# A change to a kernel

A Trainium2 kernel in raw Bass. Each change is traced through the code before it is run; then its result is given, and at the end why.

## The inputs

From the reference program:

~~~python
D_MODEL = 1024
BATCH = 1
SEQ = 512
DEPTH = 1
ATTN_WIDTH = 512
N_HEADS = 8
HEAD_DIM = 64
N_KV_GROUPS = 2
HEADS_PER_GROUP = N_HEADS // N_KV_GROUPS
KV_WIDTH = N_KV_GROUPS * HEAD_DIM
CMP_LEN = 32
CMP_STRIDE = 16
CMP_HIDDEN = 256
SEL_BLOCK = 64
SEL_TOPN = 16
WINDOW = 512
Q_BLOCK = 64
N_BRANCH = 3
ROPE_THETA = 10000.0
SSM_WIDTH = D_MODEL - ATTN_WIDTH
SSM_GROUP = 16
SSM_GROUPS = SSM_WIDTH // SSM_GROUP
SSM_STATE = 64
SSM_CHUNK = 128
DT_MIN = 1e-3
DT_MAX = 1e-1
EPS = 1e-6
IN_WIDTH = ATTN_WIDTH + 6 * KV_WIDTH + ATTN_WIDTH + N_BRANCH * N_HEADS + 2 * SSM_WIDTH
DEPTH_2 = 2
GRID_W = 64
NA_HEADS = 8
NA_HEAD_DIM = 64
NA_WIDTH = NA_HEADS * NA_HEAD_DIM
NA_WIN_R = 8
NA_WIN_C = 16
DA_HEADS = 4
DA_HEAD_DIM = 64
DA_V_DIM = 2 * DA_HEAD_DIM
DA_WIDTH = DA_HEADS * DA_V_DIM
MIX_WIDTH = NA_WIDTH + DA_WIDTH
IN_COLS = 4 * NA_WIDTH + 4 * DA_WIDTH
Q_BLOCK_2 = 128
T5_BUCKETS = 32
T5_MAX_EXACT = 8
T5_MAX_DIST = 128
NORM_EPS = 1e-6
SUBLN_EPS = 1e-5
def setup_inputs(seed=0):
    out = dict(first_inputs(seed))
    for name, value in second_inputs(seed + 1).items():
        if name != "x":
            out[name + "_2"] = value
    return out
def setup_inputs(seed=0):
    import zlib
    import numpy as np
    out = dict(_drawn_inputs(seed))
    spreads = {}
    factors = {'b_ada': 8.0,
     'norm_g': 8.0,
     'q_norm_g': 8.0,
     'k_cmp_norm_g': 8.0,
     'k_slc_norm_g': 8.0,
     'k_win_norm_g': 8.0,
     'cmp_pos_k': 8.0,
     'cmp_pos_v': 5.947,
     'cmp_w1_k': 3.843,
     'cmp_w2_k': 3.819,
     'ssm_a_re': 64.0,
     'ssm_a_im': 51.968,
     'ssm_log_dt': 64.0,
     'ssm_b_re': 64.0,
     'ssm_b_im': 64.0,
     'ssm_c_re': 64.0,
     'ssm_c_im': 60.88,
     'glu_b': 8.0,
     'norm_g_2': 6.3,
     'na_rpb_2': 7.061,
     'lambda_q2_2': 3.301,
     'subln_g_2': 8.0,
     'final_g_2': 28.415}
    for name, (base, spread) in spreads.items():
        noise = np.random.default_rng([zlib.crc32(name.encode()), seed]).standard_normal(out[name].shape)
        drawn = base * np.exp(spread * noise) if base else spread * noise
        out[name] = __import__('jax').numpy.asarray(drawn.astype(out[name].dtype))
    for name, factor in factors.items():
        out[name] = (out[name] * factor).astype(out[name].dtype)
    return out
~~~

## The kernel

This version passes the check below. Parts that the changes do not touch are left out, as marked.

~~~python
import math
from contextlib import ExitStack
import numpy as np
import concourse.bass as bass
from concourse import mybir
T = 512
D = 1024
P = 128
NT = T // P
KD = D // P
AW = 512
NH, HD, NG = 8, 64, 2
CL, CS, NCMP = 32, 16, 32
SG, SC, SN = 32, 16, 64
GP = SG // 2
LC = 8
NCH = T // LC
# ... lines 18 to 23 left out
SLOTS = 2
ARENA = 23664
UNIT = 1024
# ... lines 27 to 29 left out
GELU_A, GELU_B = math.sqrt(2.0 / math.pi), 0.044715
COLS = {}
# ... lines 32 to 39 left out
N_COLS = _lay(COLS, [("a_re", GP), ("a_im", GP), ("log_dt", GP), ("c", KD), ("norm_g", KD), ("b_ada", 2 * KD),
                     ("pos_k", 16), ("pos_v", 16), ("ssm_d", 4), ("glu_b", 4),
                     ("b_re", GP * SC), ("b_im", GP * SC), ("c_re", GP * SC), ("c_im", GP * SC),
                     ("w2_k", 2 * HD), ("w2_v", 2 * HD)])
# ... lines 44 to 48 left out
def build(nc, io):
# ... lines 50 to 54 left out
    ADD, SUB, MUL, MAX, MIN = ALU.add, ALU.subtract, ALU.mult, ALU.max, ALU.min
    ctx = ExitStack()
    with ctx:
        def sb(name, n, parts=P):
            return ctx.enter_context(nc.sbuf_tensor(name, [parts, n], fp32))
        def sb2(name, n, dtype=fp32):
            return second.enter_context(nc.sbuf_tensor(name, [P, n], dtype))
        def sem(name):
            return ctx.enter_context(nc.semaphore(name))
        def cut(view, **dims):
            return view.rearrange("p (" + " ".join(dims) + ") -> p " + " ".join(dims), **dims)
        with ExitStack() as low:
            ring_lo = low.enter_context(nc.sbuf_tensor("ring_lo", [P, SLOTS * SLOT], fp32r))
            x_hi = cut(low.enter_context(nc.sbuf_tensor("x_hi", [P, KD * T], fp32r))[:, :], k=KD, t=T)
# ... lines 69 to 76 left out
        with ExitStack() as first:
            sb1 = lambda name, n: first.enter_context(nc.sbuf_tensor(name, [P, n], fp32))
# ... lines 79 to 84 left out
            arena = sb1("arena", ARENA)
            cols = sb1("cols", N_COLS)
            cq = sb1("cq", T + NT * AW)
            causal, qr = cq[:, 0:T], cut(cq[:, T:T + NT * AW], i=NT, f=AW)
            csl_pad = cut(sb1("csl_pad", KD * 32)[:, :], k=KD, m=32)
        with ExitStack() as mid:
            sbm = lambda name, n: mid.enter_context(nc.sbuf_tensor(name, [P, n], fp32r))
            hT_r = cut(sbm("hT_r", KD * T)[:, :], k=KD, t=T)
            sbm("mid_gap", D + 5 * GP * (LC + 1) + 3 * GP * SC + 2 * NT * NH + 3 * HD)
            o_hi = cut(sbm("o_hi", 4 * UNIT)[:, :], u=4, n=UNIT)
            a_hi_t = sbm("a_hi", KD * T)
# ... lines 96 to 103 stand in the diff
        v2 = cut(sb2("v2", NT * 512)[:, :], i=NT, f=512)
# ... lines 105 to 113 left out
        bank = [ctx.enter_context(nc.psum_tensor(f"bank{i}", [P, 512], fp32)) for i in range(8)]
# ... lines 115 to 123 left out
        hT = cut(hT_t[:, :], k=KD, t=T)
# ... lines 125 to 134 left out
        u_in = cut(take(SG * NCH), g=SG, n=NCH)
        w_re = take(GP * P)
        w_im = take(GP * P)
        cl = take(SG * (LC + 1) * SC)
        rot_cs = take(2 * GP * NCH)
        rot_c, rot_s = rot_cs[:, 0:GP * NCH], rot_cs[:, GP * NCH:2 * GP * NCH]
        tmp_a = take(2048)
        tmp_b = take(2304)
        tmp_c = take(2048)
# ... lines 144 to 147 left out
        q_tok = cut(uT, i=NT, f=AW)
# ... lines 149 to 153 left out
        cl_tmp = cq[:, 0:GP * (LC + 1) * SC]
        b_st = cut(soft[:, 4 * T:4 * T + SG * SC], g=SG, c=SC)
        qTn = cut(tmp_a, h=4, t=T)
        qTr = cut(tmp_b[:, 0:2048], h=4, t=T)
# ... lines 158 to 165 stand in the diff
        gate_part = cl[:, 4096:4608]
        hid_tok = bb[0:66, 0:512]
        u_again = cut(soft[:, 0:2048], f=4, t=T)
        r8 = soft[:, 4 * T:4 * T + GP * NCH]
        qtmp = soft[:, 5 * T:6 * T]
        ang = tmp_b[:, 0:1184]
        ang2 = tmp_c[:, 0:1184]
        ang3 = tmp_a[:, 0:1184]
# ... lines 174 to 187 left out
        zr, zi, r1, em1, th, s1, s2, s3, fr, fi, hs, r_chunk = (stat(GP) for _ in range(12))
# ... lines 189 to 201 left out
        pw_r, pw_re, pw_im, pw_nim = (cut(pw[:, k * 144:(k + 1) * 144], j=LC + 1, g=GP) for k in range(4))
        bb_re, bb_im, bb_t = (bb[:, k * 256:(k + 1) * 256] for k in range(3))
        hid, hid_t = pw[:, 0:256], pw[:, 256:512]
        spent = cols[:, COLS["b_re"][0]:COLS["c_im"][1]]
        toe = [(0, cut(soft[:, 0:2048], g=16, m=P)), (16, cut(gate_b[:, :], g=8, m=P)), (24, cut(spent, g=8, m=P))]
        def toe_of(g):
            g0, part = toe[0 if g < 16 else 1 if g < 24 else 2]
            return part[:, g - g0, :]
# ... lines 210 to 217 stand in the diff
            "hid_gelu", "kc_done", "kc_ready", "kc_T", "kc_evac", "vc_done", "vblk_ready",
            "v_done", "state_ready", "y_done", "y_evac", "y_out", "y_back", "x_back", "q_stats", "q_rstd", "q_ready",
            "q_T", "q_evac", "y_pre", "y_tanh", "y_gelu", "glu_done", "glu_tanh", "ssm_ready", "cs_done", "cs_taken", "kc_used", "cs_ready",
# ... lines 221 to 227 left out
        arrive = [sem(f"weights_in_{k}") for k in range(SLOTS)]
# ... lines 229 to 251 left out
        CH_U, CH_K, CH_KW, CH_Q, CH_W1, CH_ZS, CH_ZA, CH_GLU, CH_GATE, CH_WO = 2, 3, 4, 5, 6, 8, 9, 10, 11, 13
        def landed(c):
            return 16 * sum(len(chunks[j]) - (j == CH_U) for j in range(c % SLOTS, c + 1, SLOTS))
        def part1(n):
# ... lines 256 to 259 left out
            if n < 8:
                return CH_K, KD, 512, slice(4 * (n - 6), 4 * (n - 5)), slice(256, 512), b_hi[:, n - 4]
# ... lines 262 to 268 stand in the diff
        def p_raw(n):
            c, k, w, ks, cs_, _ = part1(n)
            return slot(c, k, w)[:, ks, cs_]
        def p_lo(n):
            c, k, w, ks, cs_, _ = part1(n)
            o = c % SLOTS * SLOT
            return cut(ring_lo[:, o:o + k * w], k=k, n=w)[:, ks, cs_]
        def p_hi(n):
            _, _, _, ks, cs_, place = part1(n)
            k, w = ks.stop - ks.start, cs_.stop - cs_.start
            return cut(place[:, 0:k * w], k=k, n=w)
# ... lines 280 to 284 left out
        PT_U, PT_KC, PT_KV, PT_KW, PT_Q, PT_ZS, PT_ZA, PT_B2 = 0, 4, 6, 10, 14, 18, 22, 26
# ... lines 286 to 341 left out
            return (probT if k % 4 < 2 else probT_b)[:, k % 2, :]
# ... lines 343 to 348 stand in the diff
                if c >= SLOTS:
                    sp.wait_ge(S["w_free"], c - SLOTS + 1)
                for n, ((k, w, a, b), src) in enumerate(parts):
                    sp.dma_start(slot(c, k, w)[:, :, a:b], src).then_inc(S["u_first"] if (c, n) == (CH_U, 0) else arrive[c % SLOTS], 16)
# ... lines 353 to 358 left out
                elif c == CH_KW:
                    sp.wait_ge(S["proj_evac"], PT_U + 4)
                    sp.dma_start(u_dram.rearrange("(f p) s n -> p f (s n)", p=P), cut(uT, f=4, t=T)).then_inc(S["u_out"], 16)
                    sp.wait_ge(S["u_out"], 16)
# ... lines 363 to 375 stand in the diff
                        sp.dma_start(y_dram[:, t, :].rearrange("(g c) n -> c g n", c=SC),
                                     u_in[t * SC:(t + 1) * SC, :, :]).then_inc(S["y_out"], 16)
                    sp.wait_ge(S["y_done"], 4)
                    sp.dma_start(u_again, u_dram.rearrange("(f p) s n -> p f (s n)", p=P)).then_inc(S["y_back"], 16)
# ... lines 380 to 397 left out
        def _(pool):
            steps = [0]
            def settle(ins):
                ins.then_inc(S["pool_step"], 1)
                steps[0] += 1
                pool.wait_ge(S["pool_step"], steps[0])
            def inv_root(mean, eps, done, of):
                settle(pool.tensor_scalar(of(ss), of(ss), 1.0 / mean, eps, MUL, ADD))
# ... lines 406 to 417 stand in the diff
            pool.wait_ge(S["xT_done"], 2 * NT)
            settle(pool.memset(x2[:, :, :, T - 1:T + 2 * CS], 0.0))
# ... lines 420 to 454 stand in the diff
            pool.wait_ge(S["ssm_ready"], 4)
            for f in range(4, KD):
                settle(pool.tensor_copy(a_hi[:, f, :], hT[:, f, :]))
                pool.tensor_tensor(hT_r[:, f, :], hT[:, f, :], a_hi[:, f, :].bitcast(fp32), SUB).then_inc(S["ssm_lo"], 1)
# ... lines 459 to 472 left out
            def x_rstd(r):
# ... lines 474 to 495 left out
        def _(act):
            steps = [0]
            def settle(ins):
                ins.then_inc(S["act_step"], 1)
                steps[0] += 1
                act.wait_ge(S["act_step"], steps[0])
# ... lines 502 to 528 left out
            def proj(p):
                act.wait_ge(S["proj_done"], p + 1)
# ... lines 531 to 541 stand in the diff
                elif n == 10:
# ... lines 543 to 579 stand in the diff
                for g in range(NG):
                    act.activation(x2[0:HD, s, g, 0:T], src[g * HD:(g + 1) * HD, :], ACT.Copy)
                    ins = act.activation(x2[HD:P, s, g, 0:T - 1], src[g * HD:(g + 1) * HD, 1:T], ACT.Copy)
                ins.then_inc(S["proj_evac"], 1)
                part_hi(8 + s)
            part_hi(10)
# ... lines 586 to 626 stand in the diff
                act.activation(cut(zth[:, f, :], s=LC, n=NCH), src, ACT.Tanh, scale=0.5).then_inc(S["proj_evac"], 1)
            def move_za(i):
                src = proj(PT_ZA + i)
                act.activation(zaT[:, i, :], src[:, :], ACT.Copy, scale=0.5)
                act.activation(zath[:, i, :], src[:, :], ACT.Tanh, scale=0.5).then_inc(S["proj_evac"], 1)
            def move_q(i):
                act.wait_ge(S["q_T"], i + 1)
                tok = slice(i * P, (i + 1) * P)
# ... lines 635 to 653 stand in the diff
                        half_ = slice(u * HD, (u + 1) * HD)
                        ins = act.activation(kcT[half_, :, u, :], cut(bank[7][half_, 0:NG * NCMP], g=NG, j=NCMP), ACT.Copy)
# ... lines 656 to 671 left out
            def move_gate(c, part):
                act.wait_ge(S["gate_part" if part else "gate_done"], c + 1)
                dst = gate_part if part else gate_b[:, c * 512:(c + 1) * 512]
# ... lines 675 to 841 left out
        def _(pe):
            def arrived(c):
                pe.wait_ge(arrive[c % SLOTS], landed(c))
            def mm(out, lhsT, rhs, first, last):
                return pe.matmul(out, lhsT, rhs, start=first, stop=last)
# ... lines 847 to 877 left out
            mod_columns(3).then_inc(S["mod_cols"], 1)
            def mm3(out, a, b, k, first, last):
# ... lines 880 to 904 stand in the diff
                            pe.wait_ge(S["proj_evac"], p + i - 3)
                        tok = slice(i * P, (i + 1) * P)
                        for m in range(ks):
                            k = ks * j + m
                            ins = mm3(bank[(p + i) % 4][:, 0:width], (x_hi[:, k, tok], hT_r[:, k, tok]),
                                      (p_hi(n + j)[:, m, :], p_lo(n + j)[:, m, :]), k, k == 0, k == KD - 1)
                        if j == parts - 1:
                            ins.then_inc(S["proj_done"], 1)
                        elif i == NT - 1:
                            ins.then_inc(S["p_used"], 1)
# ... lines 915 to 921 stand in the diff
                proj_T(PT_KC + s, 4 + s)
            proj_tok(PT_KV, 6, 2, 256)
# ... lines 924 to 929 stand in the diff
                    pe.wait_ge(S["wt_evac"], n - 3)
                src = tmp_a if n < 4 else tmp_c
                for a in range(4):
# ... lines 933 to 942 stand in the diff
                    pe.wait_ge(S["kk_evac"], n - 3)
# ... lines 944 to 950 left out
            for part, w in enumerate((wr, wi)):
                for g in range(GP):
                    for two in range(2):
# ... lines 954 to 961 stand in the diff
                w = slot(CH_W1 + s, 16, 256)
# ... lines 963 to 969 left out
            for s in range(2):
                for m in range(2):
# ... lines 972 to 977 stand in the diff
            for n in range(4):
                two, q = n % 2, n // 2
                for a in range(8):
                    g = 2 * (8 * q + a) + two
                    w = NCH if a == 7 else 2 * NCH
                    out = bank[4 + n][:, a * NCH:a * NCH + w]
                    wide_ = lambda v: v.rearrange("p g n -> p (g n)")[:, g * NCH:g * NCH + w]
# ... lines 985 to 991 stand in the diff
                if f == 2:
                    pe.wait_ge(S["hid_gelu"], 1)
                    pe.wait_ge(S["y_evac"], 4)
# ... lines 995 to 1329 left out
        def _(dve):
            steps = [0]
            def settle(ins):
                ins.then_inc(S["vec_step"], 1)
                steps[0] += 1
                dve.wait_ge(S["vec_step"], steps[0])
            def tt(out, a, b, op):
                settle(dve.tensor_tensor(out, a, b, op))
            def ts(out, a, s1_, s2_, op0, op1):
                settle(dve.tensor_scalar(out, a, s1_, s2_, op0, op1))
            def stt(out, a, s, b, op0, op1):
                settle(dve.scalar_tensor_tensor(out, a, s, b, op0, op1))
# ... lines 1342 to 1350 left out
            dve.tensor_scalar(csl_pad[:, :, 0], csl, 0.5, None, MUL).then_inc(S["c_silu"], 1)
# ... lines 1352 to 1358 left out
                dve.tensor_scalar(xn[:, i % 2, :], x[:, i, :], rstd[:, i:i + 1], None, MUL).then_inc(S["xn_ready"], 1)
            INV, MAGIC = 1.0 / (2 * math.pi), 1.5 * 2 ** 23
            C1 = 6.28125
            C2 = float(np.float32(round((2 * math.pi - C1) * 2 ** 20) / 2 ** 20))
            C3 = 2 * math.pi - C1 - C2
            def wrap(a, k, shift=0.0):
                ts(k, a, INV, shift * INV, MUL, ADD)
                ts(k, k, MAGIC, None, ADD, ALU.bypass)
                ts(k, k, MAGIC, None, SUB, ALU.bypass)
                for c in (C1, C2, C3):
                    stt(a, k, -c, a, MUL, ADD)
                if shift:
# ... lines 1371 to 1377 stand in the diff
            tt(cut(ang_n, g=GP, n=NCH), wide_b(s2, NCH), mid_b(con("chunk"), GP), MUL)
            ts(ang_h, zi, 0.5, None, MUL, ALU.bypass)
            dve.wait_ge(S["mod_cols"], 1)
# ... lines 1381 to 1383 left out
            settle(dve.tensor_tensor(modA, modA, col("norm_g"), MUL))
# ... lines 1385 to 1406 stand in the diff
            stt(em1, th, 2.0, s2, MUL, MUL)
            ts(r1, em1, 1.0, None, ADD, ALU.bypass)
            settle(dve.memset(pw_r[:, 0, :], 1.0))
# ... lines 1410 to 1423 stand in the diff
            a_re, a_im = col("a_re"), col("a_im")
# ... lines 1425 to 1432 left out
            tt(fi, im, a_re, MUL)
# ... lines 1434 to 1439 stand in the diff
            tt(br3, wide_b(fr, SC), b_re, MUL)
            tt(bt3, wide_b(fi, SC), b_im, MUL)
            tt(br3, br3, bt3, SUB)
# ... lines 1443 to 1448 stand in the diff
                return v[:, 0:n, :].rearrange("p j g -> p g j").unsqueeze(3).to_broadcast([P, GP, n, SC])
# ... lines 1450 to 1477 stand in the diff
                    ins = dve.tensor_tensor_reduce(kc_sb[:, 0:HD], row(a)[:, sl], row(b)[:, sl], 1.0, 0.0, MUL, ADD,
# ... lines 1479 to 1482 left out
            ss3, rs3 = (cut(v[:, 0:48], i=NT, h=12) for v in (ss, rstd))
# ... lines 1484 to 1491 left out
            def squares(src, h, out, place):
                sq = cut(place, i=src.shape[1], h=h, d=HD)
                tt(sq, pairs_of(src, h), pairs_of(src, h), MUL)
                return dve.tensor_reduce(out, sq, AX.X, ADD)
# ... lines 1496 to 1511 left out
            def turn_q(r):
                two = slice(2 * r, 2 * r + 2)
# ... lines 1514 to 1526 left out
            squares(keys_w, NG, ss3[:, :, 10:12], qtmp).then_inc(S["k_stats"], 1)
            dve.wait_ge(S["k_rstd"], 1)
            scale_heads(keys_s, NG, rs3[:, :, 8:10], "ks_g")
# ... lines 1530 to 1537 stand in the diff
            settle(dve.memset(cut(r8, g=GP, n=NCH)[:, :, 0:1], 0.0))
            for hb in range(2):
# ... lines 1540 to 1543 left out
                tt(a1[:, sl], vi, rot_c[:, sl], MUL)
# ... lines 1545 to 1569 stand in the diff
# ... lines 1570 to 1580 left out
            def gelu_in(dst, src):
                tt(dst, src, src, MUL)
# ... lines 1583 to 1588 stand in the diff
            src = cut(hid, s=2, m=2, g=NG, j=NCMP)
            dve.wait_ge(S["y_done"], 4)
# ... lines 1591 to 1593 left out
# ... lines 1594 to 1599 stand in the diff
            dve.wait_ge(S["kc_used"], 1)
            dve.tensor_tensor_reduce(kc_sb[0:64, 0:HD], kc, kc, 1.0, 0.0, MUL, ADD, ss[0:64, 48:49]).then_inc(S["k_stats"], 1)
# ... lines 1602 to 1607 left out
# ... lines 1608 to 1618 stand in the diff
            yf = w_im
# ... lines 1620 to 1625 stand in the diff
            for f in range(4):
                dve.wait_ge(S["proj_evac"], PT_ZA + f + 1)
                dve.scalar_tensor_tensor(zaT[:, f, :], zath[:, f, :], 1.0, zaT[:, f, :], ADD, MUL).then_inc(S["za_ready"], 1)
# ... lines 1629 to 1714 left out
                        dve.scalar_tensor_tensor(xn[:, i % 2, :], x[:, i, :], rstd[:, i:i + 1], gain, MUL, MUL).then_inc(S["xn_ready"], 1)
# ... lines 1716 to 1939 left out
~~~

## The check

Each version is built for the chip and then run in the instruction-level simulator with its race detector on. The run must end, and the outputs must be finite and agree with the reference within bounds. A version can fail by a data race, a semaphore race, a deadlock, NaN or inf, wrong values, a read of memory that it has not written, or a refusal by the build. The simulator fills memory that was never written with NaN and refuses most reads of bytes that still belong to an earlier tile. The race detector takes semaphore waits and drains, with what follows from them, as order. Queue order serves between TensorE's matmuls and transposes, except in the row-tile case below; on another engine it does not order a compute instruction's write after an earlier compute instruction's read, whatever the distance. It also counts as data races, when nothing orders them, two engines on one PSUM bank and 32-partition quadrant, reads included; two matmuls from different row tiles of one tiling mode into one bank and quadrant; and two Pool instructions in which different Q7 cores both read or both write the same 16 partitions, the cores being counted from each operand's start partition. A wait on an engine's compute instruction covers its earlier compute instructions. Most reads of SBUF or PSUM bytes last written under another tensor's name are refused, padding included.

## Change 1, to the kernel above

~~~diff
--- before.py
+++ after.py
@@ -96,8 +96,6 @@
             a_hi, b_hi = cut(a_hi_t[:, :], k=KD, t=T), cut(a_hi_t[:, :], u=4, n=UNIT)
             sbm("arena_gap", SG * (LC + 1) * SC + 2 * GP * NCH + 2048 + 2304)
             z_hi = cut(sbm("z_hi", 2 * UNIT)[:, :], u=2, n=UNIT)
-            sbm("cols_gap", ARENA - 21248 + N_COLS + T)
-            qw_hi = cut(sbm("qw_hi", 2 * UNIT)[:, :], u=2, n=UNIT)
         second = ctx.enter_context(ExitStack())
         q_hi, q_lo, k_hi, k_lo = (cut(sb2(n, 4 * T, fp32r)[:, :], h=4, t=T) for n in ("q_hi", "q_lo", "k_hi", "k_lo"))
         bias_ring = cut(sb2("bias_ring", 4 * 1024)[:, :], b=2, j=2048)
@@ -158,8 +156,7 @@
         ksT = cut(rot_c, g=NG, t=T)
         kwT = cut(rot_s, g=NG, t=T)
         kT_all = cut(rot_cs, a=2 * NG, t=T)
-        lo = 2048 + 2048 + 2 * 2048 + 2 * 2304 + 2 * 1024
-        kk = cut(arena[0:SC, lo:lo + SG * P], g=SG, m=P)
+        kk_t = [cq[0:SC, T:T + GP * P], tmp_c[0:SC, :]]
         gate_bias = gate_b[0:1, :]
         mod_rows = soft[:, 0:2 * D]
         ada_late = [cut(arena[:, n * SLOT:(n + 1) * SLOT], k=KD, n=512) for n in range(2)]
@@ -210,8 +207,8 @@
         vdup = cut(spent[:, 0:512], k=2, g=NG, m=P)
         vblk = cut(spent[:, 512:1024], g=NG, f=256)
         S = {n: sem(n) for n in (
-            "params_in", "x_in", "u_first", "h_raw", "h_hi", "p_hi", "p_lo", "u0_lo", "p_used", "z_hi", "z_lo", "k_stats", "k_rstd", "x_stats", "x_rstd", "xn_ready", "c_tanh", "c_silu", "ada_done", "mod_row",
-            "tables_in", "za_ready", "gate_part", "gate_moved", "causal_in", "mod_cols", "h_lower", "h_upper", "qk_hi", "gate_done", "gate_ready",
+            "params_in", "x_in", "u_first", "h_raw", "h_hi", "h_read", "p_hi", "p_lo", "p_used", "cl_moved", "k_stats", "k_rstd", "x_stats", "x_rstd", "xn_ready", "c_tanh", "c_silu", "ada_done", "mod_row",
+            "tables_in", "za_ready", "gate_part", "gate_moved", "causal_in", "mod_cols", "h_lower", "qk_hi", "gate_done", "gate_ready",
             "xT_done", "xT_evac", "proj_done", "proj_evac", "w_free", "dt_ready", "zr_ready", "em_ready", "sin_ready",
             "ang_ready", "wt_ready", "wt_done", "wt_evac", "cl_ready", "kk_done", "kk_evac", "toe_in",
             "zeroed", "u_out", "u_back", "hid_evac", "hidT_done", "hid_done", "hid_ready", "hid_tanh",
@@ -262,7 +259,7 @@
             if n < 12:
                 return CH_KW, KD, 280, slice(2 * (n - 8), 2 * (n - 7)), slice(0, 280), b_hi[:, n - 8]
             if n < 16:
-                return CH_Q, KD, 512, slice(2 * (n - 12), 2 * (n - 11)), slice(0, 512), qw_hi[:, n % 2]
+                return CH_Q, KD, 512, slice(2 * (n - 12), 2 * (n - 11)), slice(0, 512), b_hi[:, n - 12]
             f = (n - 16) % 4
             place = b_hi[:, 2 + f % 2] if n < 20 else z_hi[:, f % 2]
             return (CH_ZS if n < 20 else CH_ZA), KD, 512, slice(0, KD), slice(f * P, (f + 1) * P), place
@@ -343,6 +340,11 @@
         block = ctx.enter_context(nc.Block())
         @block.sync
         def _(sp):
+            def send_toe(g0, part):
+                kk = cut(kk_t[g0 // 16], g=16, m=P)
+                for s in range(LC):
+                    sp.dma_start(part[s * SC:(s + 1) * SC, :, (LC - 1 - s) * SC:P],
+                                 kk[:, g0 % 16:g0 % 16 + part.shape[1], 0:(s + 1) * SC]).then_inc(S["toe_in"], 16)
             for i in range(NT):
                 sp.dma_start(x[:, i, :], io["x"][i * P:(i + 1) * P, :]).then_inc(S["x_in"], 16)
             for c, parts in enumerate(chunks):
@@ -363,13 +365,14 @@
                     for s in range(LC):
                         sp.dma_start(u_in[s * SC:(s + 1) * SC, :, :],
                                      u_dram[:, LC - 1 - s, :].rearrange("(g c) n -> c g n", c=SC)).then_inc(S["u_back"], 16)
-                elif c == CH_W1:
+                elif c == CH_W1 + 1:
                     sp.wait_ge(S["zeroed"], 2)
+                    sp.wait_ge(S["kk_evac"], 4)
+                    send_toe(*toe[1])
+                    send_toe(*toe[2])
+                elif c == CH_ZS:
                     sp.wait_ge(S["kk_evac"], 8)
-                    for g0, part in toe:
-                        for s in range(LC):
-                            sp.dma_start(part[s * SC:(s + 1) * SC, :, (LC - 1 - s) * SC:P],
-                                         kk[:, g0:g0 + part.shape[1], 0:(s + 1) * SC]).then_inc(S["toe_in"], 16)
+                    send_toe(*toe[0])
                 elif c == CH_ZA:
                     sp.wait_ge(S["y_evac"], 4)
                     for t in range(LC):
@@ -406,12 +409,6 @@
                 pool.tensor_tensor(of(rstd), of(ss), of(mhalf), ALU.pow).then_inc(S[done], 1)
             def by_tile(v):
                 return cut(v[:, 0:48], i=NT, h=12)
-            def part_lo(n):
-                pool.wait_ge(S["p_hi"], n + 1)
-                pool.tensor_tensor(p_lo(n), p_raw(n), p_hi(n).bitcast(fp32), SUB).then_inc(S["p_lo"], 1)
-            def za_lo(f):
-                pool.wait_ge(S["z_hi"], f + 1)
-                pool.tensor_tensor(p_lo(20 + f), p_raw(20 + f), p_hi(20 + f).bitcast(fp32), SUB).then_inc(S["z_lo"], 1)
             settle(pool.memset(mhalf, -0.5))
             pool.wait_ge(S["x_stats"], 1)
             inv_root(D, EPS, "x_rstd", lambda v: v[:, 0:NT])
@@ -420,35 +417,18 @@
             pool.wait_ge(S["params_in"], 32)
             settle(pool.tensor_copy(x2[:, 0, 0, T:T + 2 * CS:2], col("pos_k")))
             pool.tensor_copy(x2[:, 1, 0, T:T + 2 * CS:2], col("pos_v")).then_inc(S["zeroed"], 1)
-            for k in range(4, KD):
-                pool.wait_ge(S["h_hi"], k + 1)
-                pool.tensor_tensor(hT_r[:, k, :], hT[:, k, :], x_hi[:, k, :].bitcast(fp32), SUB).then_inc(S["h_upper"], 1)
-            for n in range(1, 4):
-                part_lo(n)
+            pool.wait_ge(S["mod_cols"], 1)
             settle(pool.memset(soft[:, 0:2048], 0.0))
             settle(pool.memset(gate_b[:, :], 0.0))
-            for n in range(4, 12):
-                part_lo(n)
-            pool.wait_ge(S["cl_ready"], 1)
+            pool.wait_ge(S["cl_ready"], 2)
             pool.memset(spent, 0.0).then_inc(S["zeroed"], 1)
-            part_lo(12)
             pool.wait_ge(S["k_stats"], 1)
             inv_root(HD, EPS, "k_rstd", lambda v: by_tile(v)[:, :, 8:12])
-            for n in range(13, 16):
-                part_lo(n)
             for r in range(2):
                 pool.wait_ge(S["q_stats"], r + 1)
                 inv_root(HD, EPS, "q_rstd", lambda v: by_tile(v)[:, 2 * r:2 * r + 2, 0:8])
-            part_lo(16)
-            part_lo(17)
-            za_lo(0)
-            za_lo(1)
-            part_lo(18)
-            part_lo(19)
             pool.wait_ge(S["k_stats"], 2)
             inv_root(HD, EPS, "k_rstd", lambda v: v[0:NG * NCMP, 48:49])
-            za_lo(2)
-            za_lo(3)
             pool.wait_ge(S["proj_done"], PT_ZA + 4)
             for i in range(NT):
                 pool.dma_start(x[:, i, :], io["x"].rearrange("(r c) f -> c r f", r=GROWS)[16 * i:16 * (i + 1)]).then_inc(S["x_back"], 16)
@@ -531,11 +511,11 @@
                 return bank[p % 4]
             def part_hi(n):
                 c = part1(n)[0]
-                if n < 2:
+                if n == 1:
                     act.wait_ge(S["u_first"], 16)
                 else:
                     act.wait_ge(arrive[c % SLOTS], landed(c))
-                if 4 <= n < 8:
+                if 5 <= n < 8:
                     act.wait_ge(S["proj_done"], PT_U + n - 3)
                 elif n in (8, 9):
                     act.wait_ge(S["proj_done"], PT_KC + n - 7)
@@ -543,37 +523,35 @@
                     act.wait_ge(S["p_used"], 1)
                 elif n == 11:
                     act.wait_ge(S["proj_done"], PT_KV + 4)
-                elif n in (12, 13):
-                    act.wait_ge(S["cl_ready"], 1)
-                elif n in (14, 15):
-                    act.wait_ge(S["p_used"], n - 9)
+                elif n in (12, 13, 14):
+                    act.wait_ge(S["p_used"], n - 10)
+                elif n == 15:
+                    act.wait_ge(S["proj_done"], PT_KW + 4)
                 elif n in (16, 17):
                     act.wait_ge(S["v_done"], 1)
                 elif n in (18, 19):
                     act.wait_ge(S["proj_done"], PT_ZS + n - 17)
+                elif n in (20, 21):
+                    act.wait_ge(S["y_done"], 4)
+                elif n in (22, 23):
+                    act.wait_ge(S["proj_done"], PT_ZA + n - 21)
                 act.activation(p_hi(n), p_raw(n), ACT.Copy).then_inc(S["p_hi"], 1)
-            def za_hi(f):
-                act.wait_ge(arrive[CH_ZA % SLOTS], landed(CH_ZA))
-                if f < 2:
-                    act.wait_ge(S["y_done"], 4)
-                else:
-                    act.wait_ge(S["proj_done"], PT_ZA + f - 1)
-                act.activation(p_hi(20 + f), p_raw(20 + f), ACT.Copy).then_inc(S["z_hi"], 1)
+            part_hi(1)
             for k in range(KD):
                 act.wait_ge(S["h_raw"], k + 1)
                 act.activation(x_hi[:, k, :], hT[:, k, :], ACT.Copy).then_inc(S["h_hi"], 1)
-                if k == 3:
-                    part_hi(0)
-            for n in range(1, 4):
+            for n in range(2, 5):
                 part_hi(n)
             for f in range(4):
-                if f == 2:
-                    act.wait_ge(S["ang_ready"], 1)
-                    act.activation(ang3, ang, ACT.Sin).then_inc(S["sin_ready"], 1)
-                    act.activation(ang2, ang2, ACT.Sin).then_inc(S["sin_ready"], 1)
                 src = proj(PT_U + f)[:, :].rearrange("p (n s) -> p s n", s=LC)
                 act.activation(cut(uT[:, f * T:(f + 1) * T], s=LC, n=NCH), src, ACT.Copy).then_inc(S["proj_evac"], 1)
-                part_hi(4 + f)
+                if f:
+                    part_hi(4 + f)
+            act.wait_ge(S["ang_ready"], 1)
+            act.activation(ang3[:, 0:160], ang[:, 0:160], ACT.Sin).then_inc(S["sin_ready"], 1)
+            act.activation(ang2[:, 0:160], ang2[:, 0:160], ACT.Sin).then_inc(S["sin_ready"], 1)
+            act.activation(rot_s, ang[:, 160:1184], ACT.Sin).then_inc(S["sin_ready"], 1)
+            act.activation(rot_c, ang2[:, 160:1184], ACT.Sin).then_inc(S["sin_ready"], 1)
             act.wait_ge(S["zeroed"], 1)
             for s in range(2):
                 src = proj(PT_KC + s)
@@ -586,41 +564,45 @@
             for i in range(NT):
                 src = proj(PT_KV + i)
                 act.activation(kvs[:, i, :], src[:, 0:256], ACT.Copy).then_inc(S["proj_evac"], 1)
-            part_hi(11)
+            for n in range(11, 15):
+                part_hi(n)
             for i in range(NT):
                 src = proj(PT_KW + i)
                 act.activation(kvw[:, i, :], src[:, 0:280], ACT.Copy).then_inc(S["proj_evac"], 1)
-            for n in range(8):
-                act.wait_ge(S["wt_done"], n + 1)
-                dst = w_re if n < 4 else w_im
-                act.activation(dst[:, (n % 4) * 512:(n % 4 + 1) * 512], bank[4 + n % 4][:, :], ACT.Copy).then_inc(S["wt_evac"], 1)
-            part_hi(12)
-            for n in range(8):
-                act.wait_ge(S["kk_done"], n + 1)
-                two, q = n % 2, n // 2
-                dst = cut(arena[0:SC, lo:lo + SG * P], q=4, a=4, b=2, m=P)[:, q, :, two, :]
-                act.activation(dst, cut(bank[4 + n % 4][0:SC, :], a=4, m=P), ACT.Copy).then_inc(S["kk_evac"], 1)
-            for n in range(13, 16):
-                part_hi(n)
+            part_hi(15)
+            act.wait_ge(S["wt_ready"], 1)
+            for part, v in enumerate((bb_re, bb_im)):
+                for two in range(2):
+                    act.activation(b_st.rearrange("p (g u) c -> p g u c", u=2)[part * SN:(part + 1) * SN, :, two, :],
+                                   cut(v[two * SN:(two + 1) * SN, :], g=GP, c=SC), ACT.Copy).then_inc(S["cl_moved"], 1)
+            def move_cl(part):
+                act.wait_ge(S["cl_ready"], part + 1)
+                cl5 = cl.rearrange("p (g u m) -> p g u m", g=GP, u=2)
+                for two in range(2):
+                    act.activation(cl5[part * SN:(part + 1) * SN, :, two, :],
+                                   cut(cl_tmp[two * SN:(two + 1) * SN, :], g=GP, m=(LC + 1) * SC), ACT.Copy).then_inc(S["cl_moved"], 1)
+            move_cl(0)
+            move_cl(1)
             for i in range(NT):
                 src = proj(PT_Q + i)
                 if i == 0:
                     act.wait_ge(S["u_out"], 16)
                 act.activation(q_tok[:, i, :], src[:, :], ACT.Copy).then_inc(S["proj_evac"], 1)
+            for n in range(8):
+                act.wait_ge(S["wt_done"], n + 1)
+                dst = w_re if n < 4 else w_im
+                act.activation(dst[:, (n % 4) * 512:(n % 4 + 1) * 512], bank[4 + n % 4][:, :], ACT.Copy).then_inc(S["wt_evac"], 1)
+            for n in range(8):
+                act.wait_ge(S["kk_done"], n + 1)
+                two, q = n % 2, (2 + n // 2) % 4
+                dst = cut(kk_t[q // 2], q=2, a=4, b=2, m=P)[:, q % 2, :, two, :]
+                act.activation(dst, cut(bank[4 + n % 4][0:SC, :], a=4, m=P), ACT.Copy).then_inc(S["kk_evac"], 1)
             act.wait_ge(S["lam_dot"], 1)
             act.activation(lam_t, lam_t, ACT.Exp).then_inc(S["lam_exp"], 1)
             for s in range(2):
                 act.wait_ge(S["hid_done"], s + 1)
                 act.activation(hid_tok[:, s * 256:(s + 1) * 256], bank[s][0:66, 0:256], ACT.Copy).then_inc(S["hid_evac"], 1)
-            part_hi(16)
-            part_hi(17)
-            for n in range(4):
-                act.wait_ge(S["y_done"], 4)
-                two, q = n % 2, n // 2
-                dst = u_in.rearrange("p (q a b) n -> p q a b n", q=2, b=2)[:, q, :, two, :]
-                act.activation(dst, cut(bank[4 + n][:, :], a=8, n=NCH), ACT.Copy).then_inc(S["y_evac"], 1)
-            za_hi(0)
-            za_hi(1)
+                part_hi(16 + s)
             def move_zs(f):
                 src = proj(PT_ZS + f)[:, :].rearrange("p (n s) -> p s n", s=LC)
                 act.activation(cut(zsT[:, f, :], s=LC, n=NCH), src, ACT.Copy, scale=0.5)
@@ -635,19 +617,26 @@
                 act.activation(qTn[:, :, tok], cut(bank[4][:, :], h=4, t=P), ACT.Copy)
                 act.activation(qTr[:, :, tok], cut(bank[5][:, :], h=4, t=P), ACT.Copy)
                 act.activation(kT_all[:, :, tok], cut(bank[6][:, :], a=2 * NG, t=P), ACT.Copy).then_inc(S["q_evac"], 1)
-            for f in range(4):
+            for f in range(2):
                 move_zs(f)
-                if f < 2:
-                    part_hi(18 + f)
-                if f == 1:
-                    act.wait_ge(S["hid_ready"], 1)
-                    act.activation(hid_t, hid_t, ACT.Tanh, scale=GELU_A).then_inc(S["hid_tanh"], 1)
+                part_hi(18 + f)
+            act.wait_ge(S["hid_ready"], 1)
+            act.activation(hid_t, hid_t, ACT.Tanh, scale=GELU_A).then_inc(S["hid_tanh"], 1)
+            for n in range(4):
+                act.wait_ge(S["y_done"], 4)
+                two, q = n % 2, n // 2
+                dst = u_in.rearrange("p (q a b) n -> p q a b n", q=2, b=2)[:, q, :, two, :]
+                act.activation(dst, cut(bank[4 + n][:, :], a=8, n=NCH), ACT.Copy).then_inc(S["y_evac"], 1)
+            part_hi(20)
+            part_hi(21)
+            for f in range(2, 4):
+                move_zs(f)
             act.wait_ge(S["proj_evac"], PT_KW + 4)
             act.activation(cut(gates, i=NT, f=24), kvw[:, :, 256:280], ACT.Tanh, scale=0.5).then_inc(S["gate_tanh"], 1)
             for i in range(NT):
                 move_za(i)
                 if i < 2:
-                    za_hi(2 + i)
+                    part_hi(22 + i)
                 if i == 0:
                     act.wait_ge(S["kc_T"], 1)
                     for u in range(2):
@@ -880,25 +869,28 @@
                 mm(out, a[0], b[0], first, False)
                 mm(out, a[1], b[0], False, False)
                 return mm(out, a[0], b[1], False, last)
-            def part_ready(n):
-                if n == 0:
-                    pe.wait_ge(S["u0_lo"], 1)
-                elif n < 20:
-                    pe.wait_ge(S["p_lo"], n)
-                else:
-                    pe.wait_ge(S["z_lo"], n - 19)
             def proj_T(p, n):
                 if p >= 4:
                     pe.wait_ge(S["proj_evac"], p - 3)
-                part_ready(n)
+                out = bank[p % 4][:, :]
                 for k in range(KD):
-                    if p == 0:
-                        pe.wait_ge(S["h_lower" if k < 4 else "h_upper"], k % 4 + 1)
-                    ins = mm3(bank[p % 4][:, :], (p_hi(n)[:, k, :], p_lo(n)[:, k, :]), (x_hi[:, k, :], hT_r[:, k, :]), k, k == 0, k == KD - 1)
+                    if k == 0:
+                        pe.wait_ge(S["p_hi"], n)
+                    if p == 1:
+                        pe.wait_ge(S["h_hi"], k + 1)
+                    mm(out, p_hi(n)[:, k, :], x_hi[:, k, :], k == 0, False)
+                for k in range(KD):
+                    if k == 0:
+                        pe.wait_ge(S["p_lo"], n)
+                    mm(out, p_lo(n)[:, k, :], x_hi[:, k, :], False, False)
+                for k in range(KD):
+                    if p == 1:
+                        pe.wait_ge(S["h_lower"], k + 1)
+                    ins = mm(out, p_hi(n)[:, k, :], hT_r[:, k, :], False, k == KD - 1)
                 ins.then_inc(S["proj_done"], 1)
             def proj_tok(p, n, parts, width):
                 for j in range(parts):
-                    part_ready(n + j)
+                    pe.wait_ge(S["p_lo"], n + j)
                     ks = KD // parts
                     for i in range(NT):
                         if j == 0:
@@ -915,7 +907,14 @@
             def used(p):
                 pe.wait_ge(S["proj_done"], p)
                 pe.sem_inc(S["w_free"], 1)
-            for f in range(4):
+            pe.wait_ge(S["u_first"], 16)
+            for k in range(KD):
+                pe.wait_ge(S["h_raw"], k + 1)
+                ins = mm(bank[0][:, :], p_raw(0)[:, k, :], hT[:, k, :], k == 0, k == KD - 1)
+                if k < KD - 1:
+                    ins.then_inc(S["h_read"], 1)
+            ins.then_inc(S["proj_done"], 1)
+            for f in range(1, 4):
                 proj_T(PT_U + f, f)
             used(PT_U + 4)
             for s in range(2):
@@ -924,6 +923,8 @@
             used(PT_KV + 4)
             proj_tok(PT_KW, 8, 4, 280)
             used(PT_KW + 4)
+            proj_tok(PT_Q, 12, 4, 512)
+            used(PT_Q + 4)
             pe.wait_ge(S["wt_ready"], 1)
             for n in range(8):
                 if n >= 4:
@@ -933,10 +934,10 @@
                     g = 4 * (n % 4) + a
                     ins = pe.transpose(bank[4 + n % 4][:, a * P:(a + 1) * P], src[:, g * P:(g + 1) * P], ident)
                 ins.then_inc(S["wt_done"], 1)
-            pe.wait_ge(S["cl_ready"], 1)
+            pe.wait_ge(S["cl_moved"], 8)
             cl3 = cut(cl, g=SG, m=(LC + 1) * SC)
             for n in range(8):
-                two, q = n % 2, n // 2
+                two, q = n % 2, (2 + n // 2) % 4
                 if n < 4:
                     pe.wait_ge(S["wt_evac"], n + 5)
                 else:
@@ -954,8 +955,6 @@
                         ins = mm(bank[4 + 2 * part + g // 8][two * SN:(two + 1) * SN, (g % 8) * NCH:(g % 8 + 1) * NCH],
                                  w[:, g, two * SN:(two + 1) * SN], u_in[:, 2 * g + two, :], True, True)
             ins.then_inc(S["v_done"], 1)
-            proj_tok(PT_Q, 12, 4, 512)
-            used(PT_Q + 4)
             for s in range(2):
                 arrived(CH_W1 + s)
                 pe.wait_ge(S["proj_evac"], PT_Q + 3 + s)
@@ -972,6 +971,8 @@
                     o = 2 * s + m
                     ins = pe.transpose(bank[0][:, o * 66:(o + 1) * 66], hid_tok[:, o * P:(o + 1) * P], ident[0:66, 0:66])
             ins.then_inc(S["hidT_done"], 1)
+            for f in range(2):
+                proj_T(PT_ZS + f, 16 + f)
             pe.wait_ge(S["toe_in"], 16 * LC * len(toe))
             pe.wait_ge(S["state_ready"], 1)
             st = cut(tmp_c, g=SG, n=NCH)
@@ -985,7 +986,7 @@
                     mm(out, toe_of(g), wide_(u_in), True, False)
                     ins = mm(out, cl3[:, g, SC:SC + P], wide_(st), False, True)
                 ins.then_inc(S["y_done"], 1)
-            for f in range(4):
+            for f in range(2, 4):
                 if f == 2:
                     pe.wait_ge(S["hid_ready"], 1)
                 proj_T(PT_ZS + f, 16 + f)
@@ -1371,7 +1372,7 @@
                     ts(a, a, shift, None, ADD, ALU.bypass)
                 ts(a, a, 3.1415925, -3.1415925, MIN, MAX)
             wrap(zi, s2)
-            ang_p, ang_n, ang_h = ang[:, 0:144], ang[:, 144:1168], ang[:, 1168:1184]
+            ang_p, ang_h, ang_n = ang[:, 0:144], ang[:, 144:160], ang[:, 160:1184]
             tt(cut(ang_p, j=LC + 1, g=GP), wide_b(con("power"), GP), mid_b(zi, LC + 1), MUL)
             ts(s2, zi, float(LC), None, MUL, ALU.bypass)
             wrap(s2, s3)
@@ -1385,22 +1386,23 @@
             dve.wait_ge(S["xT_evac"], 2 * NT)
             for k in range(KD):
                 dve.tensor_scalar(hT[:, k, :], hT[:, k, :], modA[:, k:k + 1], modS[:, k:k + 1], MUL, ADD).then_inc(S["h_raw"], 1)
-            for k in range(4):
-                if k == 1:
-                    dve.wait_ge(S["p_hi"], 1)
-                    dve.tensor_tensor(p_lo(0), p_raw(0), p_hi(0).bitcast(fp32), SUB).then_inc(S["u0_lo"], 1)
+            def part_lo(n):
+                dve.wait_ge(S["p_hi"], n)
+                dve.tensor_tensor(p_lo(n), p_raw(n), p_hi(n).bitcast(fp32), SUB).then_inc(S["p_lo"], 1)
+            part_lo(1)
+            for k in range(KD):
                 dve.wait_ge(S["h_hi"], k + 1)
+                if k < KD - 1:
+                    dve.wait_ge(S["h_read"], k + 1)
+                else:
+                    dve.wait_ge(S["proj_done"], 1)
                 dve.tensor_tensor(hT_r[:, k, :], hT[:, k, :], x_hi[:, k, :].bitcast(fp32), SUB).then_inc(S["h_lower"], 1)
-            wrap(ang[:, 0:1168], ang2[:, 0:1168])
-            settle(dve.tensor_copy(ang2, ang))
-            k2 = ang3
-            ts(k2, ang2, INV, 0.25, MUL, ADD)
-            ts(k2, k2, MAGIC, None, ADD, ALU.bypass)
-            ts(k2, k2, MAGIC, None, SUB, ALU.bypass)
-            for c in (C1, C2, C3):
-                stt(ang2, k2, -c, ang2, MUL, ADD)
-            ts(ang2, ang2, math.pi / 2, 3.1415925, ADD, MIN)
-            dve.tensor_scalar(ang2, ang2, -3.1415925, None, MAX).then_inc(S["ang_ready"], 1)
+            part_lo(2)
+            part_lo(3)
+            wrap(ang[:, 0:1184], ang2[:, 0:1184])
+            stt(ang2, ang, -1.0, ang, MUL, MAX)
+            dve.tensor_scalar(ang2, ang2, -1.0, math.pi / 2, MUL, ADD).then_inc(S["ang_ready"], 1)
+            part_lo(4)
             dve.wait_ge(S["em_ready"], 1)
             ts(s2, th, -1.0, 1.0, MUL, ADD)
             settle(dve.reciprocal(s2, s2))
@@ -1410,14 +1412,13 @@
             for j in range(1, LC + 1):
                 tt(pw_r[:, j, :], pw_r[:, j - 1, :], r1, MUL)
             settle(dve.tensor_copy(r_chunk, pw_r[:, LC, :]))
+            part_lo(5)
             dve.wait_ge(S["sin_ready"], 2)
             sn, cn = ang3, ang2
             tt(pw_re, pw_r, cut(cn[:, 0:144], j=LC + 1, g=GP), MUL)
             tt(pw_im, pw_r, cut(sn[:, 0:144], j=LC + 1, g=GP), MUL)
             ts(pw_nim, pw_im, -1.0, None, MUL, ALU.bypass)
-            settle(dve.tensor_copy(rot_c, cn[:, 144:1168]))
-            settle(dve.tensor_copy(rot_s, sn[:, 144:1168]))
-            tt(s2, sn[:, 1168:1184], sn[:, 1168:1184], MUL)
+            tt(s2, sn[:, 144:160], sn[:, 144:160], MUL)
             tt(s3, em1, cn[:, GP:2 * GP], MUL)
             stt(s3, s2, -2.0, s3, MUL, ADD)
             im = pw_im[:, 1, :]
@@ -1434,6 +1435,7 @@
             tt(s2, s3, a_im, MUL)
             tt(fi, fi, s2, SUB)
             tt(fi, fi, hs, MUL)
+            part_lo(6)
             dve.wait_ge(S["tables_in"], 32)
             b_re, b_im = (cut(col(n), g=GP, c=SC) for n in ("b_re", "b_im"))
             br3, bi3, bt3 = (cut(v, g=GP, c=SC) for v in (bb_re, bb_im, bb_t))
@@ -1443,6 +1445,7 @@
             tt(bi3, wide_b(fr, SC), b_im, MUL)
             tt(bt3, wide_b(fi, SC), b_re, MUL)
             tt(bi3, bi3, bt3, ADD)
+            part_lo(7)
             def four(v, n, inner):
                 return v.rearrange("p (g j c) -> p g j c", g=GP, j=n, c=inner)
             def powers(v, n):
@@ -1450,28 +1453,31 @@
             def over(v, n):
                 return cut(v, g=GP, c=SC).unsqueeze(2).to_broadcast([P, GP, n, SC])
             wa, wb, wc = four(tmp_a, LC, SC), four(tmp_b[:, 0:2048], LC, SC), four(tmp_c, LC, SC)
+            dve.wait_ge(S["sin_ready"], 4)
             tt(wa, powers(pw_re, LC), over(bb_re, LC), MUL)
             tt(wb, powers(pw_im, LC), over(bb_im, LC), MUL)
+            part_lo(8)
             tt(wa, wa, wb, SUB)
+            part_lo(9)
             tt(wc, powers(pw_re, LC), over(bb_im, LC), MUL)
             tt(wb, powers(pw_im, LC), over(bb_re, LC), MUL)
+            part_lo(10)
             dve.tensor_tensor(wc, wc, wb, ADD).then_inc(S["wt_ready"], 1)
             c_re, c_im = col("c_re"), col("c_im")
             ca, cb = four(cl_tmp, LC + 1, SC), four(tmp_b, LC + 1, SC)
-            cl5 = cl.rearrange("p (g u j c) -> p g u j c", g=GP, u=2, j=LC + 1, c=SC)
             tt(ca, powers(pw_re, LC + 1), over(c_re, LC + 1), MUL)
+            part_lo(11)
             tt(cb, powers(pw_im, LC + 1), over(c_im, LC + 1), MUL)
-            for two in range(2):
-                half_ = slice(two * SN, (two + 1) * SN)
-                tt(cl5[0:SN, :, two], ca[half_], cb[half_], SUB)
+            part_lo(12)
+            dve.tensor_tensor(ca, ca, cb, SUB).then_inc(S["cl_ready"], 1)
+            part_lo(13)
+            dve.wait_ge(S["cl_ready"], 1)
+            tt(cb, powers(pw_re, LC + 1), over(c_im, LC + 1), MUL)
+            dve.wait_ge(S["cl_moved"], 6)
             tt(ca, powers(pw_nim, LC + 1), over(c_re, LC + 1), MUL)
-            tt(cb, powers(pw_re, LC + 1), over(c_im, LC + 1), MUL)
-            for two in range(2):
-                half_ = slice(two * SN, (two + 1) * SN)
-                tt(cl5[SN:P, :, two], ca[half_], cb[half_], SUB)
-                for part, v in enumerate((br3, bi3)):
-                    settle(dve.tensor_copy(b_st.rearrange("p (g u) c -> p g u c", u=2)[part * SN:(part + 1) * SN, :, two, :], v[half_]))
-            dve.sem_inc(S["cl_ready"], 1)
+            part_lo(14)
+            dve.tensor_tensor(ca, ca, cb, SUB).then_inc(S["cl_ready"], 1)
+            part_lo(15)
             for l in range(LAYERS):
                 sl = slice(l * HD, (l + 1) * HD)
                 for m, (a, b) in enumerate((("lq1", "lk1"), ("lq2", "lk2"))):
@@ -1530,8 +1536,11 @@
             scale_heads(keys_w, NG, rs3[:, :, 10:12], "kw_g")
             turn_k(keys_s)
             turn_k(keys_w)
+            for r in range(2):
+                dve.wait_ge(S["proj_evac"], PT_Q + 2 * r + 2)
+                squares(q_tok[:, 2 * r:2 * r + 2], NH, ss3[:, 2 * r:2 * r + 2, 0:8],
+                        tmp_b[:, 1024 * r:1024 * (r + 1)]).then_inc(S["q_stats"], 1)
             dve.wait_ge(S["v_done"], 1)
-            dve.wait_ge(S["toe_in"], 16 * LC * len(toe))
             H = GP * NCH // 2
             a0, a1, b0, b1, c0, c1 = (v[:, k * 1024:(k + 1) * 1024] for v in (tmp_a, tmp_b, tmp_c) for k in range(2))
             settle(dve.tensor_copy(cut(r8, g=GP, n=NCH), wide_b(r_chunk, NCH)))
@@ -1545,25 +1554,24 @@
                 tt(b1[:, sl], vr, rot_s[:, sl], MUL)
             tt(a0, a0, b0, ADD)
             tt(a1, a1, b1, SUB)
+            dve.wait_ge(S["toe_in"], 16 * LC * 2)
             settle(dve.tensor_tensor_scan(c0, r8, a0, 0.0, MUL, ADD))
             settle(dve.tensor_tensor_scan(c1, r8, a1, 0.0, MUL, ADD))
+            part_lo(16)
             tt(a0, c0, rot_c, MUL)
             tt(a1, c1, rot_s, MUL)
             tt(b0, c1, rot_c, MUL)
             tt(b1, c0, rot_s, MUL)
             v3 = [cut(v, g=GP, n=NCH) for v in (a0, a1, b0, b1, c0, c1)]
-            settle(dve.memset(tmp_c, 0.0))
+            part_lo(17)
             st4 = tmp_c.rearrange("p (g u n) -> p g u n", g=GP, u=2)
+            settle(dve.memset(st4[:, :, :, 0:1], 0.0))
             for two in range(2):
                 half_ = slice(two * SN, (two + 1) * SN)
                 tt(st4[0:SN, :, two, 1:NCH], v3[0][half_, :, 0:NCH - 1], v3[1][half_, :, 0:NCH - 1], SUB)
                 tt(st4[SN:P, :, two, 1:NCH], v3[2][half_, :, 0:NCH - 1], v3[3][half_, :, 0:NCH - 1], ADD)
             dve.sem_inc(S["state_ready"], 1)
-            for r in range(2):
-                dve.wait_ge(S["proj_evac"], PT_Q + 2 * r + 2)
-                squares(q_tok[:, 2 * r:2 * r + 2], NH, ss3[:, 2 * r:2 * r + 2, 0:8], r8).then_inc(S["q_stats"], 1)
-                dve.wait_ge(S["q_stats"], r + 1)
-            for r in range(2):
+            def queries(r):
                 dve.wait_ge(S["q_rstd"], r + 1)
                 scale_heads(q_tok[:, 2 * r:2 * r + 2], NH, rs3[:, 2 * r:2 * r + 2, 0:8], "q_g")
                 turn_q(r).then_inc(S["q_ready"], 1)
@@ -1583,6 +1591,10 @@
                 ts(dst, dst, GELU_B, 1.0, MUL, ADD)
             gelu_in(hid_t, hid)
             dve.tensor_tensor(hid_t, hid_t, hid, MUL).then_inc(S["hid_ready"], 1)
+            part_lo(18)
+            part_lo(19)
+            dve.wait_ge(S["toe_in"], 16 * LC * len(toe))
+            queries(0)
             dve.wait_ge(S["hid_tanh"], 1)
             stt(hid, hid_t, 1.0, hid, ADD, MUL)
             ts(hid, hid, 0.5, None, MUL, ALU.bypass)
@@ -1594,6 +1606,8 @@
             ins.then_inc(S["hid_gelu"], 1)
             settle(dve.memset(vblk, 0.0))
             settle(dve.memset(kcT, 0.0))
+            queries(1)
+            part_lo(20)
             dve.wait_ge(S["kc_done"], 1)
             kc = kc_sb[0:64, 2 * HD:3 * HD]
             dve.tensor_copy(kc, bank[5][0:64, 0:HD]).then_inc(S["kc_used"], 1)
@@ -1608,11 +1622,13 @@
             dve.wait_ge(S["k_rstd"], 2)
             stt(kc_sb[0:64, 0:HD], kc, rstd[0:64, 48:49], row("kc_g")[0:64, :], MUL, MUL)
             dve.tensor_copy(kc_sb[0:64, HD:2 * HD], kc_sb[0:64, 0:HD]).then_inc(S["kc_ready"], 1)
+            part_lo(21)
             dve.wait_ge(S["gate_tanh"], 1)
             ts(gates, gates, 0.5, 0.5, MUL, ADD)
             dve.wait_ge(S["proj_evac"], PT_ZS + 4)
             stt(w_re, xn_t[:, 0:2048], 1.0, w_re, ADD, MUL)
             dve.wait_ge(S["y_back"], 32)
+            part_lo(22)
             for f in range(4):
                 o = COLS["ssm_d"][0] + f
                 stt(yT[:, f, :], u_again[:, f, :], cols[:, o:o + 1], yT[:, f, :], MUL, ADD)
@@ -1620,6 +1636,7 @@
             ug = u_in.rearrange("p g n -> p (g n)")
             gelu_in(ug, yf)
             dve.tensor_tensor(ug, ug, yf, MUL).then_inc(S["y_pre"], 1)
+            part_lo(23)
             dve.wait_ge(S["y_tanh"], 1)
             stt(yf, ug, 1.0, yf, ADD, MUL)
             dve.tensor_scalar(yf, yf, 0.5, None, MUL).then_inc(S["y_gelu"], 1)
~~~

### Trace

1. The hunks in order.
 - The `qw_hi` and `cols_gap` allocations go, and parts 12 to 15 move to `b_hi[:, n - 12]`.
 - `kk` splits into `kk_t = [cq[0:SC, T:T+2048], tmp_c[0:SC]]`.
 - Semaphores `h_read` and `cl_moved` are added. `u0_lo`, `z_hi`, `z_lo` and `h_upper` go.
 - SP: `send_toe` is added. Toe parts 1 and 2 are sent at chunk 7, part 0 at chunk 8, all on `toe_in`.
 - Pool: every `part_lo` and `za_lo` goes, and the memsets wait on `mod_cols` and on `cl_ready` 2.
 - ACT: new `part_hi` waits, Sin split in four, `cl` and `b_st` copied by ACT, Q moved ahead of wt and kk, and y evacuation after two ZS moves.
 - PE: projection 0 becomes one plain fp32 pass, `proj_T` runs in three sweeps, Q comes before wt, and ZS 0 and 1 come before y.
 - DVE: it takes all `part_lo(n)`, computes cosine from |angle|, changes the `cl` build, waits `toe_in` 256 before the scans, and splits `queries(r)`.

2. Projection 0. PE waits `h_raw` k+1, reads `p_raw(0)` and `hT`, and gives `h_read` for k=0..6 and `proj_done` 1 at k=7. DVE writes `hT_r[:, k]`, after `h_hi` k+1 and `h_read` k+1, or `proj_done` 1 for k=7. Does an `hT` reader survive the overwrite? ACT's read is covered by `h_hi` and PE's by the other wait. Closed.

3. Counts of `p_hi` and `p_lo`. ACT runs parts 1; 2,3,4; 5,6,7; 8,9; 10; 11..14; 15; 16,17; 18,19; 20,21; 22,23, so the count equals n after part n. DVE runs 1..23 in order and the count again equals n. PE waits `p_lo` n. Consistent.

4. Reuse of `b_hi`. Part 12 takes unit 0 from part 8. KV gives `p_used` 1, and KW's j=0,1,2 give 2,3,4. The waits are `p_used >= n - 10`: part 12 at 2, 13 at 3, 14 at 4. Part 15 waits for `PT_KW + 4`. Each matches the last read of its unit. By the gaps in `mid`, `b_hi` lies on `w_re` and `w_im`. ACT writes these from wt only after moving Q i=3, hence after `proj_done` of all Q. Parts 16 and 17 (on `w_im`) wait `v_done`. Closed.

5. Ring of low parts. `p_lo(12)` writes slot 1, where the K chunk's lows were. Part 12's high half needs chunk 5 landed, and SP issued that chunk after `w_free >= 4`, which PE gives after KV is done. `p_lo(16)` follows `p_hi` 16, which follows `v_done`. Closed.

6. Does the ACT and DVE interleave lock up? DVE stands at `cl_moved >= 6`, having issued parts up to 13. ACT needs KW finished (lows 8..11) for part 15, then `wt_ready`, then 4 copies of `b_st` and 2 of `move_cl(0)`: exactly 6. All are available. `move_cl(1)` needs `cl_ready` 2, which DVE gives after part 14, whose high half is earlier. PE's Q at j=2 waits `p_lo` 14 and follows. No cycle.

7. `cl_tmp` hazards. `tt(cb...)` follows the wait `cl_ready >= 1`, so the subtraction's read of `cb` is over. `tt(ca...)` follows `cl_moved >= 6`, so ACT's read of `cl_tmp` is over. ACT later writes `kk_t[0]`, cq columns 512..2559, over `cl_tmp`. Its wait on `kk_done` follows PE's `cl_moved >= 8`. Closed.

8. Kernel blocks. With q = (2 + n // 2) % 4, n=0..3 give q=2,2,3,3, which go to `kk_t[1]` (`tmp_c`). n=4..7 give q=0,0,1,1 into `kk_t[0]`. Column g is 8q + 2a + two. After `kk_evac` 4, groups 16..31 are complete, and `send_toe(16, ...)` and `send_toe(24, ...)` read indices 0..7 and 8..15. Does ACT overwrite `tmp_c` under PE's wt transposes? `kk_done` comes after all of them on PE. Closed.

9. `toe_in`. `send_toe` issues LC=8 DMAs, each adding 16, so 128 a part. At c=7, SP issues parts 1 and 2: 16 DMAs, 256 in sum, reading `tmp_c`. SP does not wait for them. At c=8 it waits `w_free >= 7` and `kk_evac >= 8`, then issues `send_toe(*toe[0])`: 8 more DMAs, 128 more, on the same `toe_in`. DVE waits `dve.wait_ge(S["toe_in"], 16 * LC * 2)`, that is 256 of a final 384, then scans into `c0`, which is `tmp_c[:, 0:1024]`. Can the third group's increments fill that count? That needs the third group issued before DVE's wait has been met by the first two.

10. Testing for an order. `w_free` 7 comes from PE once chunk 6 (W1, s=0) is used. The visible conditions for it are the W1 arrival and `proj_evac` PT_Q+3; neither is DVE's wait on `toe_in`. `kk_evac` 8 comes from ACT after PE, before any toe block is consumed. PE's own `toe_in` wait stands after `hidT_done` and ZS 0 and 1. DVE's next outputs, `p_lo` 16 and 17 and then `state_ready`, are later than the wait, and SP does not ask for them. So nothing orders the third group after the first sixteen have landed, or after DVE's wait. Being on one queue does not help: the Trainium skill's DMA page says completion is not FIFO per issuing engine, and that DMAs in flight sharing a semaphore can pass a count early, with one semaphore needed per in-flight slot.

11. Consequence. Increments from `toe[0]` can stand in for missing ones of `toe[1]` or `toe[2]`, so 256 does not name which DMAs landed. Then the scan may write `tmp_c` while a DMA still reads `tmp_c[0:16]`. The semaphore ambiguity comes first and the data race follows from it. It exists whatever the timing, since the detector goes by order and not by arrival. PE and the later DVE wait use the total 384, which is unambiguous.

12. Are earlier waits similar? `arrive` of chunk c+2 is issued only after `w_free` of chunk c, and waits take the full landed sum. The `y_back` wait of 32 matches a total of two DMAs as far as the lines show; its second issue is left out.

13. Sines. ACT writes `ang3[:, 0:160]`, `ang2[:, 0:160]`, `rot_s` and `rot_c`. DVE rewrites `tmp_a` only after `sin_ready` 4. Since `sin(pi/2 - |a|)` is cos a, the values hold. Closed.

14. Query squares write `tmp_b` in two halves of 1024, and the last reduce carries only `q_stats`. The next settled copy to `r8` covers it before `b0` and `b1` are written. `queries(0)` writes over `kk_t[0]` only after 384. ZS 0 and 1 use banks 2 and 3, apart from y's banks 4..7 and hid's 0 and 1; ZS 2 on bank 0 waits `hid_ready`. Closed.

15. Weighing. The only fault found is the partial `toe_in` wait of 256 with a third group free to add to it. It calls for a semaphore race report; a data race on `tmp_c` is the next candidate. The forecast is a semaphore race.

Verdict before the run: it fails with a semaphore race (chance of passing: 12 in 100).

### Result

The version failed with a semaphore race.

~~~text
SemaphoreRace: DVE (I-8088) waits for semaphore $145 toe_in >= 256, which can be met by SP (I-89) (incremented it to 16), SP (I-90) (incremented it to 32), SP (I-91) (incremented it to 48), SP (I-92) (incremented it to 64), SP (I-93) (incremented it to 80), SP (I-94) (incremented it to 96), SP (I-95) (incremented it to 112), SP (I-96) (incremented it to 128), SP (I-97) (incremented it to 144), SP (I-98) (incremented it to 160), SP (I-99) (incremented it to 176), SP (I-100) (incremented it to 192), SP (I-101) (incremented it to 208), SP (I-102) (incremented it to 224), SP (I-103) (incremented it to 240), SP (I-104) (incremented it to 256) and also by SP (I-93) (incremented it to 80), SP (I-94) (incremented it to 96), SP (I-95) (incremented it to 112), SP (I-96) (incremented it to 128), SP (I-97) (incremented it to 144), SP (I-98) (incremented it to 160), SP (I-99) (incremented it to 176),
~~~

## Trying a fix

Steps 9 to 11 found this: I-89 to I-104 are the 16 DMAs of `toe[1]` and `toe[2]`, and the cut second list shifts by one 128-count group. A `toe_in` wait of 256 before `send_toe(*toe[0])` orders the third group behind the counted increments.

~~~diff
--- before.py
+++ after.py
@@ -373,4 +373,5 @@
                 elif c == CH_ZS:
                     sp.wait_ge(S["kk_evac"], 8)
+                    sp.wait_ge(S["toe_in"], 16 * LC * 2)
                     send_toe(*toe[0])
                 elif c == CH_ZA:
~~~

The last eight increments now follow all sixteen that DVE's wait of 256 counts, so they cannot stand in for them; the waits of 384 keep their total. SP's new wait needs only DMAs already issued, so no cycle arises. The remaining risk is a fault hidden behind the first one, most likely in scratch that left-out lines share with `kk_t`, or in the new DVE order. Chance of passing: 77 in 100.

The patched version passed the check.

The run confirms the wait in SP as enough in the simulator; the patched version was not run on a chip. The try's "shifts by one 128-count group" is false: the second list starts at I-93, so it leaves out four DMAs, or 64. The patch cures the fault, but also orders `toe[0]` and SP's later issues after the landing of the earlier groups. A separate semaphore for `toe[0]` in `send_toe`, with matching waits, would need neither order.

## Why change 1 failed

The rule for DMAs such as these is that an increment which a wait does not count must be ordered after the wait or after the increments that it counts. The message shows the breach, and the Trainium skill's DMA page warns of DMAs in flight that share a semaphore. Before the change, DVE waited for the whole total. A chip could be harmed (not run): the scan into `c0` could overwrite `tmp_c` while a DMA still reads `kk_t[1]` there.

The trace in hindsight. The forecast before the run was right, and steps 9 to 11 decided it. The `w_free` count of 4 in step 5, the `w_free` source in step 10, the second `y_back` DMA in step 12 and the `queries(0)` overwrite in step 14 rest partly on left-out lines. The patched version passed with all the rest of the change kept, which bears out in the simulator what the trace found on `b_hi` reuse, `cl_moved`, the sines and the query squares. The data race on `tmp_c` that step 11 expected to follow was not reported; the patched version removes its cause.

To carry over. When a change splits one batch of DMAs into groups issued at different points and waits for a partial total, check that every later group on that semaphore is ordered after the wait or after the increments that the wait counts; otherwise add that order or give the group its own semaphore.
